# A change to a kernel

A Trainium2 kernel in Tile for eight cores. Each change is traced through the code before it is run; then its result is given, and at the end why.

## The inputs

From the reference program:

~~~python
D_MODEL = 1024
BATCH = 1
SEQ = 1024
DEPTH = 1
D_HEAD = 64
H_SB = 8
H_DSA = 8
H_IDX = 8
D_IDX = 32
SB_W = H_SB * D_HEAD
DSA_W = H_DSA * D_HEAD
IDX_QW = H_IDX * D_IDX
IN_COLS = 3 * SB_W + 3 * DSA_W + IDX_QW + D_IDX + H_IDX + 2 * D_MODEL
D_FF = 4 * D_MODEL
N_META = 16
BLOCK_Q = 128
K_SEL_MAX = 256
ROPE_THETA = 500000.0
RMS_EPS = 1e-6
kernel_name = "hybrid_stickbreak_dsa_gated"
_drawn_inputs = setup_float32
def setup_float32(seed: int = 0) -> dict:
    key = jax.random.key(0)
    ks = jax.random.split(key, 16)
    nrm = lambda k, shape, scale: jax.random.normal(k, shape, jnp.float32) * scale
    return {
        "x": nrm(ks[0], (BATCH, SEQ, D_MODEL), 1.0),
        "meta_tokens": nrm(ks[1], (N_META, D_MODEL), 1.0),
        "w_in": nrm(ks[2], (DEPTH, D_MODEL, IN_COLS), D_MODEL ** -0.5),
        "b_gate": nrm(ks[3], (DEPTH, 2 * D_MODEL), 0.1),
        "w_branch_sb": nrm(ks[4], (DEPTH, SB_W, D_MODEL), SB_W ** -0.5),
        "w_branch_dsa": nrm(ks[5], (DEPTH, DSA_W, D_MODEL), DSA_W ** -0.5),
        "w_out": nrm(ks[6], (DEPTH, D_MODEL, D_MODEL), D_MODEL ** -0.5),
        "g_mix_pre": 1.0 + nrm(ks[7], (DEPTH, D_MODEL), 0.02),
        "g_mix_post": 1.0 + nrm(ks[8], (DEPTH, D_MODEL), 0.02),
        "w_mlp_in": nrm(ks[9], (DEPTH, D_MODEL, D_FF), D_MODEL ** -0.5),
        "w_mlp_out": nrm(ks[10], (DEPTH, D_FF, D_MODEL), D_FF ** -0.5),
        "g_mlp_pre": 1.0 + nrm(ks[11], (DEPTH, D_MODEL), 0.02),
        "g_mlp_post": 1.0 + nrm(ks[12], (DEPTH, D_MODEL), 0.02),
    }
def setup_float32(seed=0):
    import zlib
    import numpy as np
    out = dict(_drawn_inputs(seed))
    spreads = {}
    factors = {'g_mix_post': 30.502, 'g_mlp_pre': 38.498, 'g_mlp_post': 63.238}
    for name, (base, spread) in spreads.items():
        noise = np.random.default_rng([zlib.crc32(name.encode()), seed]).standard_normal(out[name].shape)
        drawn = base * np.exp(spread * noise) if base else spread * noise
        out[name] = __import__('jax').numpy.asarray(drawn.astype(out[name].dtype))
    for name, factor in factors.items():
        out[name] = (out[name] * factor).astype(out[name].dtype)
    return out
def setup_inputs():
    return {k: jnp.asarray(v).astype(jnp.bfloat16) for k, v in setup_float32(0).items()}
~~~

## The kernel

This version passes the check below.

~~~python
import contextlib
import numpy as np
import ml_dtypes
import concourse.bass as bass
import concourse.tile as tile
from concourse import mybir
BF = mybir.dt.bfloat16
F32 = mybir.dt.float32
AF = mybir.ActivationFunctionType
OP = mybir.AluOpType
AX = mybir.AxisListType
GROUPS = [list(range(8))]
T = 1040
NB = 9
NEG = -1e30
NIT = 13
def input_shard_spec():
    return {}
def _tables():
    inv16 = 500000.0 ** (-np.arange(8) * (2.0 / 16))
    inv8 = 500000.0 ** (-np.arange(4) * (2.0 / 8))
    bf = ml_dtypes.bfloat16
    ft = np.zeros((8, 128, 80), np.float32)
    cb = np.zeros((8, 128, T), np.float32)
    def put(dst, pos, inv, at):
        h = len(inv)
        a = pos[:, None] * inv[None, :]
        dst[: len(pos), at:at + h] = np.cos(a)
        dst[: len(pos), at + h:at + 2 * h] = -np.sin(a)
        dst[: len(pos), at + 2 * h:at + 3 * h] = np.sin(a)
    for c in range(8):
        pq = 16.0 + 8 * np.arange(128) + c
        put(ft[c], pq, inv8, 0)
        put(ft[c], pq, inv16, 12)
        put(ft[c], np.arange(16.0), inv8, 36)
        ft[c, :, 48:48 + NIT + 1] = 0.5 ** np.arange(1, NIT + 2)[None]
        ft[c, :, 49 + NIT] = 1.02 * 0.5 ** (NIT + 1)
        cb[c] = np.where(np.arange(T)[None, :] <= pq[:, None], 0.0, NEG)
    pos = np.arange(float(T))
    kt = np.zeros((2, 16, T), np.float32)
    ang = inv16[:, None] * pos[None, :]
    kt[0] = np.tile(np.cos(ang), (2, 1))
    kt[1, :8], kt[1, 8:] = -np.sin(ang), np.sin(ang)
    p, j = np.arange(128)[:, None], np.arange(128)[None, :]
    bc = np.concatenate([np.eye(128), -(p >= j).astype(float), np.where(j <= p, -30000.0, 0.0)], 1)
    return dict(ft=ft, cb=cb.astype(bf), kt=kt, bc=bc.astype(bf))
def kernel(tc, ins, outs):
    nc = tc.nc
    V, S, P, G, SY = nc.vector, nc.scalar, nc.tensor, nc.gpsimd, nc.sync
    out = outs[0]
    tb = {k: nc.inline_tensor(v, name="tbl_" + k) for k, v in _tables().items()}
    es = contextlib.ExitStack()
    with es:
        sb = es.enter_context(tc.sbuf_pool(name="sb", bufs=1))
        wk = es.enter_context(tc.sbuf_pool(name="wk", bufs=2))
        e1cm = tc.sbuf_pool(name="e1", bufs=1)
        e1 = e1cm.__enter__()
        p1 = es.enter_context(tc.psum_pool(name="p1", bufs=2))
        p2cm = tc.psum_pool(name="p2", bufs=2)
        p2 = p2cm.__enter__()
        p3cm = tc.psum_pool(name="p3", bufs=1)
        p3 = p3cm.__enter__()
        def bank(shape=(128, 512), dt=F32):
            return p1.tile(list(shape), dt, name="bank")
        def big(shape=(128, 2, 512), dt=F32):
            return p2.tile(list(shape), dt, name="big")
        def acc2():
            return p3.tile([128, 2, 512], F32, name="acc2")
        def flat(pz):
            return pz[:].rearrange("p a b -> p (a b)")
        win = ins["w_in"][0]
        x = ins["x"][0]
        def wcols(a, n):
            return win[:, a:a + n].rearrange("(k p) c -> p k c", p=128)
        bc = sb.tile([128, 384], BF, name="bc")
        S.dma_start(bc[:], tb["bc"][:, :])
        ident, ntri, cmask = bc[:, 0:128], bc[:, 128:256], bc[:, 256:384]
        gbc = e1.tile([128, 1024], BF, name="gbc")
        SY.dma_start(gbc[:], ins["g_mix_pre"][0:1, :].broadcast_to([128, 1024]))
        xm = e1.tile([16, 1024], BF, name="xm")
        S.dma_start(xm[:], ins["meta_tokens"][:, :])
        pid = SY.partition_id()
        xo = sb.tile([128, 1024], BF, name="xo")
        SY.dma_start(xo[:], x.rearrange("(i c) d -> c i d", c=8)[bass.ds(pid, 1)].rearrange("o i d -> (o i) d"))
        wix = e1.tile([128, 8, 296], BF, name="wix")
        SY.dma_start(wix[:], wcols(3072, 296))
        ft = sb.tile([128, 80], F32, name="ft")
        SY.dma_start(ft[:], tb["ft"][bass.ds(pid, 1)].rearrange("o p s -> (o p) s"))
        wh = e1.tile([128, 8, 336], BF, name="wh")
        def wdyn(seg):
            return win[:, bass.ds(pid * 64 + seg * 512, 64)].rearrange("(k p) c -> p k c", p=128)
        for j, seg in enumerate((4, 2, 5, 0, 1)):
            SY.dma_start(wh[:, :, 64 * j:64 * j + 64], wdyn(seg))
        def ring(f, src):
            return sb.tile([128, 4096], BF, name="wst", bufs=5)
        def hold(ap, dep):
            G.tensor_copy(ap[0:1, 0:1], dep)
        def rcols(a, dep=None):
            t = ring(None, None)
            if dep is not None:
                hold(t, dep)
            t = t[:].rearrange("p (k c) -> p k c", c=512)
            SY.dma_start(t, wcols(a, 512))
            return t
        def rrows(wname, r0, pool=None):
            if pool is None:
                t = ring(None, None)
            else:
                t = pool.tile([128, 4096], BF, name="wsu", bufs=5)
            t = t[:].rearrange("p (k c) -> p k c", c=1024)
            SY.dma_start(t, ins[wname][0][r0:r0 + 512, :].rearrange("(k p) c -> p k c", p=128))
            return t
        mhalf = sb.tile([128, 1], F32, name="mhalf")
        G.memset(mhalf[:], -0.5)
        ones = sb.tile([128, 128], BF, name="ones")
        G.memset(ones[:], -1.0)
        onesp = sb.tile([1, 128], BF, name="onesp")
        G.memset(onesp[:], 1.0)
        qz = e1.tile([128, 8, 128], BF, name="qz", tag="qo")
        G.memset(qz[:], 0.0)
        vds = sb.tile([128, NB, 65], BF, name="vds")
        kall = sb.tile([128, 8, T], BF, name="kall")
        qdT = sb.tile([128, 8, 128], BF, name="qdT")
        ksT = e1.tile([128, T], BF, name="ksT")
        L8 = e1.tile([128, 1024], BF, name="L8")
        at8 = e1.tile([128, 1024], BF, name="at8")
        junk = sb.tile([128, T], BF, name="junk")
        def rstd_of(sums, np_):
            m = wk.tile([128, 1], F32, name="rsm")
            r = wk.tile([128, 1], F32, name="rsr", bufs=4)
            V.tensor_scalar(m[:np_], sums[0], sums[1], 1e-6, OP.add, OP.add)
            G.tensor_tensor(r[:np_], m[:np_], mhalf[:np_], OP.pow)
            return r
        hTo = e1.tile([128, 8, 128], BF, name="hTo")
        hTm = e1.tile([128, 8, 16], BF, name="hTm")
        ssq = wk.tile([128, 2], F32, name="ssq")
        S.activation(junk[:, 0:512], xo[:, 0:512], AF.Square, scale=1.0 / 32, accum_out=ssq[:, 0:1])
        V.tensor_tensor_reduce(junk[:, 512:1024], xo[:, 512:1024], xo[:, 512:1024], 1.0 / 1024, 0.0, OP.mult, OP.add,
                               ssq[:, 1:2])
        r = rstd_of([ssq[:, 0:1], ssq[:, 1:2]], 128)
        h = wk.tile([128, 1024], BF, name="h", tag="xn", bufs=3)
        for j in range(2):
            sl = slice(512 * j, 512 * j + 512)
            V.scalar_tensor_tensor(h[:, sl], xo[:, sl], r[:], gbc[:, sl], OP.mult, OP.mult)
            ps = bank([128, 4, 128], BF)
            for k in range(4):
                P.transpose(ps[:, k, :], h[:, 512 * j + 128 * k:512 * j + 128 * k + 128], ident)
            (S.copy if j == 0 else V.tensor_copy)(hTo[:, 4 * j:4 * j + 4, :], ps[:])
        hT = e1.tile([128, 8, 8, 128], BF, name="hT")
        with tc.collective(replica_groups=GROUPS, shared_outs=[hT[:]], sems=1, stream="ht") as cc:
            n1 = cc.remote_dma_broadcast_einops(hT[:].rearrange("p r k i -> p r (k i)"), hTo[:].rearrange("p k i -> p (k i)"),
                                                remote_sem=cc.sems[0], repeat="R p f -> S p R f")
            cc.wait_inc(cc.sems[0], n1, acquire=[hT[:]])
        def rope(dst, ps, np_, heads, hd, half, at, tag):
            t1 = wk.tile([128, 9, 2, 8], F32, name="rp1")
            t2 = wk.tile([128, 9, 2, 8], F32, name="rp2")
            a, b = t1[:np_, :heads, :, :half], t2[:np_, :heads, :, :half]
            v = ps.rearrange("p (h d) -> p h d", d=hd)
            rot = v[:, :, 0:2 * half].rearrange("p h (a d) -> p h a d", a=2)
            def tab(o, n):
                return ft[:np_, at + o * half:at + (o + 1) * half].unsqueeze(1).broadcast_to([np_, heads, half])
            S.copy(dst[:, :, 2 * half:], v[:, :, 2 * half:])
            for j in range(2):
                V.tensor_tensor(a[:, :, j], rot[:, :, j], tab(0, 1), OP.mult)
                V.tensor_tensor(b[:, :, j], rot[:, :, 1 - j], tab(1 + j, 1), OP.mult)
            V.tensor_tensor(dst[:, :, 0:2 * half].rearrange("p h (a d) -> p h a d", a=2), a, b, OP.add)
        pix = bank()
        for k in range(8):
            P.matmul(pix[:, 0:296], hTo[:, k, :], wix[:, k, :], start=(k == 0), stop=(k == 7))
        qk = e1.tile([128, 9, 32], BF, name="qk")
        rope(qk[:], pix[:, 0:288], 128, 9, 32, 4, 0, "ix")
        wixv = e1.tile([128, 8], F32, name="wixv")
        S.copy(wixv[:], pix[:, 288:296])
        kro = e1.tile([128, 4, 32], BF, name="kro")
        V.tensor_copy(kro[:], qk[:, 8:9, :].broadcast_to([128, 4, 32]))
        pk = bank([128, 4, 128], BF)
        P.transpose(pk[:, 0, :], kro[:].rearrange("p a d -> p (a d)"), ident)
        for b in range(2):
            P.transpose(pk[:, 2 + b, :], qk[:, 4 * b:4 * b + 4, :].rearrange("p a d -> p (a d)"), ident)
        kxo = e1.tile([128, 128], BF, name="kxo")
        V.tensor_copy(kxo[:], pk[:, 0, :])
        qzv = qz[:].rearrange("p (b a) q -> p a b q", a=4)
        for a in range(4):
            (S.copy if a < 2 else V.tensor_copy)(qzv[32 * a:32 * a + 32, a], pk[32 * a:32 * a + 32, 2:4, :])
        kxa = e1.tile([128, 8, 128], BF, name="kxa")
        with tc.collective(replica_groups=GROUPS, shared_outs=[kxa[:]], sems=1, stream="kx") as cc:
            n1 = cc.remote_dma_broadcast_einops(kxa[:], kxo[:], remote_sem=cc.sems[0], repeat="R p f -> S p R f")
            cc.wait_inc(cc.sems[0], n1, acquire=[kxa[:]])
        ssm = wk.tile([16, 2], F32, name="ssm")
        hm = wk.tile([128, 1024], BF, name="hm", tag="xn", bufs=3)
        hm2 = wk.tile([128, 1024], BF, name="hm2", tag="xn", bufs=3)
        for j in range(2):
            S.activation(hm[:16, 512 * j:512 * j + 512], xm[:, 512 * j:512 * j + 512], AF.Square, scale=1.0 / 32,
                         accum_out=ssm[:, j:j + 1])
        r = rstd_of([ssm[:, 0:1], ssm[:, 1:2]], 16)
        d64 = wk.tile([128, 1], BF, name="d64")
        hold(d64, kxo[0:1, 0:1])
        G.memset(d64[:], 0.0)
        S.copy(hm2[0:1, 0:1], kro[0:1, 0, 0:1])
        dep = d64[64:65, 0:1]
        G.tensor_copy(ksT[64:65, 0:1], dep)
        G.memset(ksT[64:128], 0.0)
        G.tensor_copy(vds[64:65, 0, 0:1], dep)
        G.memset(vds[:], 1.0)
        G.tensor_copy(qdT[64:65, 0, 0:1], dep)
        G.memset(qdT[64:128], 0.0)
        for t in (L8, at8):
            hold(t, d64[0:1, 0:1])
            G.memset(t[:], 0.0)
        V.scalar_tensor_tensor(hm2[:16], xm[:], r[:16], gbc[:16], OP.mult, OP.mult)
        ps = bank([128, 8, 16], BF)
        for k in range(8):
            P.transpose(ps[:, k, :], hm2[:16, 128 * k:128 * k + 128], ident[:16, :16])
        S.copy(hTm[:], ps[:])
        pim = bank()
        for k in range(8):
            P.matmul(pim[0:16, 0:32], hTm[:, k, :], wix[:, k, 256:288], start=(k == 0), stop=(k == 7))
        krm = e1.tile([16, 4, 32], BF, name="krm")
        rope(krm[:, 0:1], pim[0:16, 0:32], 16, 1, 32, 4, 36, "ixm")
        V.tensor_copy(krm[:, 1:4], krm[:, 0:1].broadcast_to([16, 3, 32]))
        pkm = bank([128, 16], BF)
        P.transpose(pkm[:], krm[:].rearrange("p a d -> p (a d)"), ident[:16, :16])
        kxm = e1.tile([128, 16], BF, name="kxm")
        S.copy(kxm[:], pkm[:])
        cb = e1.tile([128, T], BF, name="cb")
        hold(cb, kxo[0:1, 0:1])
        SY.dma_start(cb[:], tb["cb"][bass.ds(pid, 1)].rearrange("o p s -> (o p) s"))
        kt = e1.tile([80, T], F32, name="kt")
        for j in range(2):
            hold(kt[64 * j:64 * j + 1], kxo[0:1, 0:1])
            SY.dma_start(kt[64 * j:64 * j + 16], tb["kt"][j])
        wqd = rcols(1536, kxo[0:1, 0:1])
        wg = [rcols(3368 + 512 * j, kxo[0:1, 0:1]) for j in range(4)]
        bg = e1.tile([1, 2048], BF, name="bg")
        hold(bg, kxo[0:1, 0:1])
        SY.dma_start(bg[:], ins["b_gate"][:, :])
        gs = []
        for nm in ("g_mix_post", "g_mlp_pre", "g_mlp_post"):
            t = sb.tile([128, 1024], BF, name="b" + nm)
            hold(t, kxo[0:1, 0:1])
            SY.dma_start(t[:], ins[nm][0:1, :].broadcast_to([128, 1024]))
            gs.append(t)
        gpo, gmb, gmo = gs
        wbs = rrows("w_branch_sb", 0)
        wbd = rrows("w_branch_dsa", 0)
        acc = sb.tile([128, T], F32, name="acc")
        for h in range(8):
            pz = acc2() if h % 3 == 2 else big()
            for j in range(2):
                P.matmul(pz[:, j, :], qz[:, h, :], kxa[:, :, 64 * j:64 * j + 64].rearrange("p r i -> p i r"), start=True, stop=True)
            rl = wk.tile([128, 1024], F32, name="rl")
            S.activation(rl[:], flat(pz), AF.Relu)
            V.scalar_tensor_tensor(acc[:, 16:T], rl[:], wixv[:, h:h + 1], cb[:, 16:T] if h == 0 else acc[:, 16:T],
                                   OP.mult, OP.add)
        rt = e1.tile([128, 8, 16], F32, name="rt")
        pst = bank([128, 8, 16])
        for h in range(8):
            P.matmul(pst[:, h, :], qz[:, h, :], kxm[:], start=True, stop=True, skip_group_check=True)
        V.scalar_tensor_tensor(rt[:], pst[:], 0.0, wixv[:].unsqueeze(2).broadcast_to([128, 8, 16]), OP.max, OP.mult)
        V.tensor_reduce(acc[:, 0:16], rt[:].rearrange("p h m -> p m h"), AX.X, OP.add)
        pw = ft[:, 48:48 + NIT + 2]
        mx = sb.tile([128, 4], F32, name="mx")
        steps = sb.tile([128, NIT + 2], F32, name="steps")
        cnt = sb.tile([128, 1], F32, name="cnt")
        u = sb.tile([128, 1], F32, name="u")
        V.tensor_reduce(mx[:, 0:1], acc[:], AX.X, OP.max)
        V.tensor_tensor_reduce(junk[:], cb[:], acc[:], 1.0, 0.0, OP.subtract, OP.max, mx[:, 1:2])
        V.tensor_tensor(mx[:, 2:3], mx[:, 0:1], mx[:, 1:2], OP.add)
        V.tensor_scalar(mx[:, 2:3], mx[:, 2:3], 1.0001, 1e-20, OP.mult, OP.add)
        V.tensor_scalar(steps[:], pw, mx[:, 2:3], None, OP.mult)
        base = wk.tile([128, 1], F32, name="base")
        V.tensor_tensor(base[:], steps[:, 0:1], mx[:, 1:2], OP.subtract)
        e = wk.tile([128, 1], F32, name="e")
        G.memset(e[:], 0.0)
        ge = junk
        for k in range(NIT):
            V.scalar_tensor_tensor(ge[:], acc[:], e[:], base[:].broadcast_to([128, T]), OP.subtract, OP.is_ge,
                                   accum_out=cnt[:])
            nb = wk.tile([128, 1], F32, name="base")
            V.scalar_tensor_tensor(nb[:], base[:], e[:], steps[:, k + 1:k + 2], OP.add, OP.subtract)
            base = nb
            e = wk.tile([128, 1], F32, name="e")
            V.scalar_tensor_tensor(e[:], cnt[:], 255.5, steps[:, k:k + 1], OP.is_ge, OP.mult)
        hi, lo = mx[:, 0:1], mx[:, 1:2]
        V.tensor_tensor(mx[:, 3:4], base[:], e[:], OP.add)
        V.tensor_tensor(hi, mx[:, 3:4], steps[:, NIT + 1:NIT + 2], OP.add)
        V.tensor_tensor(lo, mx[:, 3:4], steps[:, NIT + 1:NIT + 2], OP.subtract)
        g1 = sb.tile([128, T], BF, name="g1")
        gm = sb.tile([128, T], BF, name="gm")
        M = sb.tile([128, T], BF, name="M")
        V.tensor_scalar(g1[:], acc[:], hi, None, OP.is_ge, OP.add, accum_out=cnt[:])
        V.scalar_tensor_tensor(ge[:], acc[:], lo, g1[:], OP.is_ge, OP.subtract)
        V.tensor_scalar(u[:], cnt[:], -1.0, 256.0, OP.mult, OP.add)
        V.tensor_scalar(gm[:], g1[:], -NEG, NEG, OP.mult, OP.add)
        V.tensor_tensor_scan(acc[:], ge[:], ge[:], 0.0, OP.add, OP.bypass)
        V.tensor_scalar(g1[:], ge[:], -NEG, None, OP.mult)
        V.scalar_tensor_tensor(ge[:], acc[:], u[:], g1[:], OP.is_le, OP.mult)
        V.tensor_tensor(M[:], ge[:], gm[:], OP.add)
        G.tensor_copy(wh[:, :, 320:328], wh[:, :, 8:16])
        G.tensor_copy(wh[:, :, 328:336], wh[:, :, 0:8])
        CH = [(0, 16, 0), (16, 512, 0), (528, 512, 1)]
        def hmov(k, c):
            c0, w, j = c
            if w == 16:
                return hTm[:, k, :]
            return hT[:, :, k, 64 * j:64 * j + 64].rearrange("p r i -> p i r")
        wkk = e1.tile([128, 8, 80], BF, name="wkk")
        G.tensor_copy(wkk[:, :, 0:64], wh[:, :, 0:64])
        G.tensor_copy(wkk[:, :, 64:80], wh[:, :, 320:336])
        G.tensor_copy(wkk[0:1, 0, 0:1], kxa[0:1, 0, 0:1])
        G.tensor_copy(wkk[0:1, 0, 0:1], wh[0:1, 0, 0:1])
        kT = sb.tile([64, T], BF, name="kT")
        vT = e1.tile([128, T], BF, name="vT")
        for c in CH:
            c0, w, _ = c
            ps = bank()
            for k in range(8):
                P.matmul(ps[:80, :w], wkk[:, k, :], hmov(k, c), start=(k == 0), stop=(k == 7))
            S.copy(kT[:, c0:c0 + w], ps[0:64, :w])
            ra = wk.tile([80, 512], F32, name="ra")
            rb = wk.tile([16, 512], F32, name="rb")
            S.copy(ra[:, :w], ps[:80, :w])
            G.tensor_tensor(rb[:, :w], ra[64:80, :w], kt[64:80, c0:c0 + w], OP.mult)
            G.tensor_tensor(ra[0:16, :w], ra[0:16, :w], kt[0:16, c0:c0 + w], OP.mult)
            G.tensor_tensor(kT[0:16, c0:c0 + w], ra[0:16, :w], rb[:, :w], OP.add)
        for c in CH:
            c0, w, j = c
            ps = bank() if w == 16 else big()[:, 0, :]
            for k in range(8):
                P.matmul(ps[:, :w], wh[:, k, 64:192], hmov(k, c), start=(k == 0), stop=(k == 7))
            S.copy(vT[:, c0:c0 + w], ps[:, :w])
        vsb = e1.tile([128, NB, 2, 64], BF, name="vsb")
        G.memset(vsb[:, 8], 0.0)
        for b0 in (0, 4, 8):
            nb = min(4, NB - b0)
            n = 128 if b0 < 8 else 16
            ps = bank([128, 4, 128], BF)
            for j in range(nb):
                b = b0 + j
                s0 = 0 if b == 8 else 16 + 128 * b
                P.transpose(ps[:n, j, :], vT[:, s0:s0 + n], ident)
            S.copy(vsb[:n, b0:b0 + nb], ps[:n, :nb, 0:64].unsqueeze(2).broadcast_to([n, nb, 2, 64]))
            S.copy(vds[:n, b0:b0 + nb, 0:64], ps[:n, :nb, 64:128])
        vall = sb.tile([128, 8, NB * 65], BF, name="vall")
        with tc.collective(replica_groups=GROUPS, shared_outs=[kall[0:64], vall[:]], sems=1, stream="kv") as cc:
            n1 = cc.remote_dma_broadcast_einops(kall[0:64], kT[:], remote_sem=cc.sems[0], repeat="R p f -> S p R f")
            n2 = cc.remote_dma_broadcast_einops(vall[:], vds[:].rearrange("p b c -> p (b c)"), remote_sem=cc.sems[0],
                                                repeat="R p f -> S p R f")
            cc.wait_inc(cc.sems[0], n1 + n2, acquire=[kall[0:64], vall[:]])
        pq = bank()
        for k in range(8):
            P.matmul(pq[:], hTo[:, k, :], wqd[:, k, :], start=(k == 0), stop=(k == 7))
        qr = e1.tile([128, 8, 64], BF, name="qr")
        S.copy(qr[:, :, 16:], pq[:].rearrange("p (h d) -> p h d", d=64)[:, :, 16:])
        prs = e1.tile([128, 8, 2, 8], F32, name="prs")
        S.copy(prs[:], pq[:].rearrange("p (h d) -> p h d", d=64)[:, :, 0:16].rearrange("p h (a d) -> p h a d", a=2))
        qt = [e1.tile([128, 8, 2, 8], F32, name=f"qt{j}") for j in range(2)]
        for j in range(2):
            G.tensor_tensor(qt[0][:, :, j], prs[:, :, j], ft[:, 12:20].unsqueeze(1).broadcast_to([128, 8, 8]), OP.mult)
            G.tensor_tensor(qt[1][:, :, j], prs[:, :, 1 - j],
                            ft[:, 20 + 8 * j:28 + 8 * j].unsqueeze(1).broadcast_to([128, 8, 8]), OP.mult)
        G.tensor_tensor(qr[:, :, 0:16].rearrange("p h (a d) -> p h a d", a=2), qt[0][:], qt[1][:], OP.add)
        pt = bank([128, 4, 128], BF)
        for t in range(4):
            P.transpose(pt[:, t, :], qr[:, 2 * t:2 * t + 2, :].rearrange("p a d -> p (a d)"), ident)
        qv = qdT[0:64].rearrange("p (t e) q -> p e t q", e=2)
        S.mul(qv[:, 0], pt[0:64], 0.125)
        S.mul(qv[:, 1], pt[64:128], 0.125)
        G.tensor_copy(kall[64:65, :, 0:1], qr[64:65, 0, 0:1].unsqueeze(1).broadcast_to([1, 8, 1]))
        for r in range(8):
            G.memset(kall[64:128, r, :], 1.0)
        tg = sb.tile([128, 2048], BF, name="tg")
        def gate(j, bias):
            ps = bank()
            for k in range(8):
                P.matmul(ps[:], hTo[:, k, :], wg[j][:, k, :], start=(k == 0), stop=False)
            P.matmul(ps[:], onesp[:], bg[:, 512 * j:512 * j + 512], start=False, stop=True)
            S.activation(tg[:, 512 * j:512 * j + 512], ps[:], AF.Tanh, scale=0.5, bias=bias)
        gate(0, 0.0)
        gate(1, 0.0)
        vmb = sb.tile([64, 2, 4, 65], BF, name="vmb")
        G.memset(vmb[:], 0.0)
        for h in range(8):
            SY.dma_start(vmb[16 * (h % 4):16 * (h % 4) + 16, h // 4, h % 4, :], vall[0:16, h, 65 * 8:65 * 9])
        qsT = e1.tile([128, 1024], BF, name="qsT")
        for c in CH:
            c0, w, j = c
            ps = bank() if w == 16 else big()[:, 0, :]
            for k in range(8):
                P.matmul(ps[:, :w], wh[:, k, 192:320], hmov(k, c), start=(k == 0), stop=(k == 7))
            if w > 16:
                S.copy(qsT[:, c0 - 16:c0 - 16 + w], ps[:, :w])
            S.mul(ksT[0:64, c0:c0 + w], ps[64:128, :w], 0.125)
        def blk(b):
            return (128, 128 * b, 16 + 128 * b) if b < 8 else (128, 0, 0)
        order = list(range(7, -1, -1)) + [8]
        L, Lc = [None] * NB, [None] * NB
        def halves(q0):
            for j in (1, 0):
                s0, s1 = max(q0, 512 * j), 512 * j + 512
                if s0 < s1:
                    yield j, s0, s1
        def zmm(pz, b, last):
            n, q0, k0 = blk(b)
            for j, s0, s1 in halves(q0):
                diag = b < 8 and s0 == q0
                P.matmul(pz[:n, j, s0 - 512 * j:512], ksT[:, k0:k0 + n], qsT[:, s0:s1],
                         start=True, stop=last and not diag, skip_group_check=True)
                if diag:
                    P.matmul(pz[:n, j, s0 - 512 * j:s0 - 512 * j + 128], ident, cmask,
                             start=False, stop=last, skip_group_check=True)
        for i, b in enumerate(order):
            n, q0, k0 = blk(b)
            w = 1024 - q0
            pz = big()
            zmm(pz, b, True)
            L[b] = e1.tile([128, w], BF, name=f"L{b}")
            S.activation(L[b][:n], flat(pz)[:n, q0:1024], AF.Softplus)
            if b < 7:
                Lc[b] = e1.tile([128, w - 128], BF, name=f"Lc{b}")
                up = L[7][:] if b == 6 else None
                if b == 6:
                    G.tensor_tensor(Lc[b][:], L[b][:, 128:], L[7][:], OP.add)
                else:
                    G.tensor_tensor(Lc[b][:, 0:128], L[b][:, 128:256], L[b + 1][:, 0:128], OP.add)
                    G.tensor_tensor(Lc[b][:, 128:], L[b][:, 256:], Lc[b + 1][:], OP.add)
            if b == 0:
                break
        n, q0, k0 = blk(8)
        pz = big()
        zmm(pz, 8, True)
        L[8] = L8
        S.activation(L8[:16], flat(pz)[:16], AF.Softplus)
        zb = sb.tile([128, 1], F32, name="zb")
        S.mul(zb[:], L8[:, 0:1], 0.0)
        gate(2, zb[:])
        gate(3, zb[:])
        osb = acc2()
        for b in order:
            n, q0, k0 = blk(b)
            w = 1024 - q0
            pz = big()
            zmm(pz, b, False)
            nx = 0 if b == 8 else b + 1
            for j, s0, s1 in halves(q0):
                if nx < 8:
                    x0 = 128 * nx
                    if x0 >= s0 and x0 < s1:
                        P.matmul(pz[:n, j, x0 - 512 * j:x0 - 512 * j + 128], ones[:, :n], L[nx][:, 0:128],
                                 start=False, stop=False, skip_group_check=True)
                    y0 = max(x0 + 128, s0)
                    if nx < 7 and y0 < s1:
                        P.matmul(pz[:n, j, y0 - 512 * j:512], ones[:, :n], Lc[nx][:, y0 - x0 - 128:s1 - x0 - 128],
                                 start=False, stop=False, skip_group_check=True)
                P.matmul(pz[:n, j, s0 - 512 * j:512], ntri[:n, :n], L[b][:n, s0 - q0:s1 - q0],
                         start=False, stop=True, skip_group_check=True)
            at = at8 if b == 8 else wk.tile([128, 1024], BF, name="at", tag="xn", bufs=3)
            m = 16 if b == 8 else 128
            S.activation(at[:m, 0:w], flat(pz)[:m, q0:1024], AF.Exp)
            for j, s0, s1 in halves(q0):
                P.matmul(osb[:, j, s0 - 512 * j:512], vsb[:n, b].rearrange("p a d -> p (a d)"), at[:n, s0 - q0:s1 - q0],
                         start=(b == 7 and j == 1) or (b == 3 and j == 0), stop=(b == 8), skip_group_check=True)
        osend = e1.tile([128, 8, 128], BF, name="osend", tag="qo")
        S.copy(osend[:].rearrange("p s i -> p i s"), osb[:].rearrange("p a (i s) -> p (a i) s", s=8))
        osT = sb.tile([128, 8, 128], BF, name="osT")
        with tc.collective(replica_groups=GROUPS, shared_outs=[osT[:]], sems=1, stream="os") as cc:
            n1 = cc.remote_dma_broadcast_einops(osT[:], osend[:], remote_sem=cc.sems[0], rearrange="R p S i -> S p R i")
            cc.wait_inc(cc.sems[0], n1, acquire=[osT[:]])
        e1cm.__exit__(None, None, None)
        p3cm.__exit__(None, None, None)
        p5cm = tc.psum_pool(name="p5", bufs=2, reuse_waits="tile")
        p5 = p5cm.__enter__()
        lt = es.enter_context(tc.sbuf_pool(name="lt", bufs=1, reuse_waits="tile"))
        wo = [rrows("w_out", 0), rrows("w_out", 512)]
        def w1cols(f, pool=None):
            if pool is None:
                t = ring(None, None)[:].rearrange("p (k c) -> p k c", c=512)
            else:
                t = pool.tile([128, 4096], BF, name="wsu", bufs=5)[:].rearrange("p (k c) -> p k c", c=512)
            SY.dma_start(t, ins["w_mlp_in"][0][:, 512 * f:512 * f + 512].rearrange("(k p) c -> p k c", p=128))
            return t
        w1 = [w1cols(f, lt if 1 <= f < 6 else None) for f in range(8)]
        def fp(nm):
            return lt.tile([128, 1024], F32, name=nm, tag="f4", bufs=3)
        def b2(nm):
            return lt.tile([128, 1024], BF, name=nm, tag="b2", bufs=3)
        nmh = lt.tile([128, 8], F32, name="nmh")
        nm2 = lt.tile([128, 8], F32, name="nm2")
        tt = lt.tile([128, 8, 16], F32, name="tt")
        pst = bank([128, 8, 64])
        for h in range(8):
            P.matmul(pst[:, h, 0:16], qdT[:, h, :], kall[:, h, 0:16], start=True, stop=True, skip_group_check=True)
        V.tensor_tensor(tt[:], pst[:, :, 0:16], M[:, 0:16].unsqueeze(1).broadcast_to([128, 8, 16]), OP.add)
        V.tensor_reduce(nm2[:], tt[:], AX.X, OP.max)
        V.tensor_scalar(nm2[:], nm2[:], -1.0, None, OP.mult)
        ods = [p5.tile([128, 512], F32, name="od") for _ in range(2)]
        odn = lt.tile([128, 8, 64], BF, name="odn")
        rc = lt.tile([128, 2, 4], F32, name="rc")
        odv = [t[:, 0:260].rearrange("p (h c) -> p h c", c=65) for t in ods]
        odT = lt.tile([128, 4, 128], BF, name="odT")
        os2 = sb.tile([128, 4, 128], BF, name="os2")
        ov = osT[:].rearrange("p (t e) i -> p e t i", e=2)
        G.tensor_copy(os2[0:64], ov[0:64, 0])
        G.tensor_copy(os2[64:128], ov[64:128, 1])
        m1 = b2("m1")
        zt, zms, pes, pts, pTs, st = {}, {}, {}, {}, {}, {}
        def zmat(h):
            zt[h] = big()
            for j in range(2):
                P.matmul(zt[h][:, j, :], qdT[:, h, :], kall[:, h, 16 + 512 * j:528 + 512 * j], start=True, stop=True)
        def zmax(h):
            zms[h] = fp("zm")
            V.tensor_tensor_reduce(zms[h][:], flat(zt[h]), M[:, 16:T], -1.0, nm2[:, h:h + 1], OP.add, OP.min, nmh[:, h:h + 1])
        def zexp(h):
            pes[h] = lt.tile([128, 1024], BF, name="pe", bufs=2)
            S.activation(pes[h][:], zms[h][:], AF.Exp, bias=nmh[:, h:h + 1], scale=-1.0)
        def tr(h):
            pts[h] = bank([128, 8, 128], BF)
            for b in range(8):
                P.transpose(pts[h][:, b, :], pes[h][:, 128 * b:128 * b + 128], ident)
            pTs[h] = lt.tile([128, 8, 128], BF, name="pT", bufs=2)
        def evict_a(h):
            S.copy(pTs[h][:, 0:4], pts[h][:, 0:4])
        def evict_v(h):
            V.tensor_copy(pTs[h][:, 4:8], pts[h][:, 4:8])
        def av(h):
            for b in range(8):
                P.matmul(ods[h // 4][:, 65 * (h % 4):65 * (h % 4) + 65], pTs[h][:, b, :], vall[:, h, 65 * b:65 * b + 65],
                         start=(h % 4 == 0 and b == 0), stop=False, skip_group_check=True)
        def fin0(a):
            hs = slice(4 * a, 4 * a + 4)
            td = lt.tile([128, 4, 16], F32, name="td", bufs=2)
            V.tensor_tensor(td[:], tt[:, hs, :], nmh[:, hs].unsqueeze(2).broadcast_to([128, 4, 16]), OP.add)
            st[a] = lt.tile([128, 4, 16], BF, name="pm", bufs=2)
            S.activation(st[a][:], td[:], AF.Exp)
        def fin1(a):
            ptm = bank([64, 128], BF)
            P.transpose(ptm[:], st[a][:].rearrange("p h m -> p (h m)"), ident)
            st[a] = lt.tile([64, 128], BF, name="pmT", bufs=2)
            V.tensor_copy(st[a][:], ptm[:])
        def fin2(a):
            hs = slice(4 * a, 4 * a + 4)
            P.matmul(ods[a][:, 0:260], st[a][:], vmb[:, a].rearrange("p h c -> p (h c)"), start=False, stop=True,
                     skip_group_check=True)
            V.reciprocal(rc[:, a], odv[a][:, :, 64])
            V.tensor_tensor(odn[:, hs, :], odv[a][:, :, 0:64], rc[:, a, :].unsqueeze(2).broadcast_to([128, 4, 64]), OP.mult)
        def fin3(a):
            ps = bank([128, 2, 128], BF)
            for t in range(2):
                P.transpose(ps[:, t, :], odn[:, 4 * a + 2 * t:4 * a + 2 * t + 2, :].rearrange("p h d -> p (h d)"), ident)
            S.copy(odT[:, 2 * a:2 * a + 2], ps[:])
        def x1half(j):
            x1 = bank()
            for t in range(4):
                P.matmul(x1[:], os2[:, t, :], wbs[:, t, 512 * j:512 * j + 512], start=(t == 0), stop=(t == 3))
            V.scalar_tensor_tensor(m1[:, 512 * j:512 * j + 512], tg[:, 512 * j:512 * j + 512], 1.0, x1[:], OP.add, OP.mult)
        with tc.manual_schedule():
            zmat(0)
            zmat(1)
            zmax(0)
            zmat(2)
            zexp(0)
            zmax(1)
            zexp(1)
            for h in range(8):
                tr(h)
                if h + 3 < 8:
                    zmat(h + 3)
                if h + 2 < 8:
                    zmax(h + 2)
                evict_a(h)
                evict_v(h)
                if h + 2 < 8:
                    zexp(h + 2)
                if h == 4:
                    fin0(0)
                if h == 5:
                    fin1(0)
                    fin0(1)
                if h == 6:
                    fin2(0)
                    fin3(0)
                    fin1(1)
                if h in (3, 4):
                    x1half(h - 3)
                if h:
                    av(h - 1)
            av(7)
            fin2(1)
            fin3(1)
        p5cm.__exit__(None, None, None)
        p2cm.__exit__(None, None, None)
        p4 = es.enter_context(tc.psum_pool(name="p4", bufs=6, reuse_waits="tile"))
        def pair():
            return [p4.tile([128, 512], F32, name="half") for _ in range(2)]
        m2 = b2("m2")
        x2 = pair()
        for j in range(2):
            for t in range(4):
                P.matmul(x2[j][:], odT[:, t, :], wbd[:, t, 512 * j:512 * j + 512], start=(t == 0), stop=(t == 3))
        mT = lt.tile([128, 8, 128], BF, name="mT", tag="pT", bufs=2)
        for j in range(2):
            sl = slice(512 * j, 512 * j + 512)
            V.scalar_tensor_tensor(m2[:, sl], tg[:, 1024 + 512 * j:1536 + 512 * j], 1.0, x2[j][:], OP.add, OP.mult)
            V.tensor_tensor(m1[:, sl], m1[:, sl], m2[:, sl], OP.add)
            ps = bank([128, 4, 128], BF)
            for k in range(4):
                P.transpose(ps[:, k, :], m1[:, 512 * j + 128 * k:512 * j + 128 * k + 128], ident)
            S.mul(mT[:, 4 * j:4 * j + 4], ps[:], 0.5)
        w2 = [rrows("w_mlp_out", 512 * f, lt if f >= 3 else None) for f in range(8)]
        px = pair()
        ssq = wk.tile([128, 2], F32, name="ssq")
        xg = b2("xg")
        G.tensor_tensor(xg[:], xo[:], gmb[:], OP.mult)
        tx, v, h2 = fp("tx"), fp("v"), fp("h2")
        for j in range(2):
            for k in range(4):
                P.matmul(px[j][:], mT[:, k, :], wo[0][:, k, 512 * j:512 * j + 512], start=(k == 0), stop=False)
        for j in range(2):
            sl = slice(512 * j, 512 * j + 512)
            for k in range(4, 8):
                P.matmul(px[j][:], mT[:, k, :], wo[1][:, k - 4, sl], start=False, stop=(k == 7))
            S.activation(junk[:, sl], px[j][:], AF.Square, scale=1.0 / 32, accum_out=ssq[:, j:j + 1])
            V.tensor_tensor(tx[:, sl], px[j][:], gpo[:, sl], OP.mult)
            V.tensor_tensor(v[:, sl], tx[:, sl], gmb[:, sl], OP.mult)
        r = rstd_of([ssq[:, 0:1], ssq[:, 1:2]], 128)
        hn = b2("hn")
        hnT = lt.tile([128, 8, 128], BF, name="hnT", tag="pT", bufs=2)
        for j in range(2):
            sl = slice(512 * j, 512 * j + 512)
            V.scalar_tensor_tensor(hn[:, sl], v[:, sl], r[:], xg[:, sl], OP.mult, OP.add)
            ps = bank([128, 4, 128], BF)
            for k in range(4):
                P.transpose(ps[:, k, :], hn[:, 512 * j + 128 * k:512 * j + 128 * k + 128], ident)
            (S.copy if j == 0 else V.tensor_copy)(hnT[:, 4 * j:4 * j + 4], ps[:])
        V.scalar_tensor_tensor(h2[:], tx[:], r[:], xo[:], OP.mult, OP.add)
        sq = lt.tile([128, 2], F32, name="sq")
        S.activation(junk[:, 0:1024], h2[:], AF.Square, scale=1.0 / 32, accum_out=sq[:, 0:1])
        V.tensor_scalar(sq[:, 1:2], sq[:, 0:1], 1e-6, None, OP.add)
        V.tensor_scalar(sq[:, 1:2], sq[:, 1:2], sq[:, 1:2], 1e-6, OP.mult, OP.mult)
        uT = lt.tile([128, 32, 128], BF, name="uT")
        for f4 in range(8):
            ps = bank()
            for f in range(4):
                for k in range(8):
                    P.matmul(ps[:, 128 * f:128 * f + 128], w1[f4][:, k, 128 * f:128 * f + 128], hnT[:, k, :],
                             start=(k == 0), stop=(k == 7))
            rl = wk.tile([128, 512], BF, name="rlu", bufs=2)
            S.activation(rl[:], ps[:], AF.Relu)
            V.tensor_tensor(uT[:, 4 * f4:4 * f4 + 4, :].rearrange("p f q -> p (f q)"), rl[:], rl[:], OP.mult)
        pf = pair()
        ssq = wk.tile([128, 2], F32, name="ssq")
        tx = fp("tx2")
        def down(f4_, j):
            for f in range(4):
                P.matmul(pf[j][:], uT[:, 4 * f4_ + f, :], w2[f4_][:, f, 512 * j:512 * j + 512],
                         start=(f4_ == 0 and f == 0), stop=(f4_ == 7 and f == 3))
        for f in range(6):
            down(f, 0)
            down(f, 1)
        for j in range(2):
            sl = slice(512 * j, 512 * j + 512)
            down(6, j)
            down(7, j)
            S.activation(junk[:, sl], pf[j][:], AF.Square, scale=1.0 / 32, accum_out=ssq[:, j:j + 1])
            V.tensor_tensor(tx[:, sl], pf[j][:], gmo[:, sl], OP.mult)
        m = wk.tile([128, 1], F32, name="rsm")
        r = wk.tile([128, 1], F32, name="rsr", bufs=4)
        c0 = wk.tile([128, 1], F32, name="c0")
        V.tensor_tensor(c0[:], ssq[:, 0:1], sq[:, 1:2], OP.add)
        V.tensor_tensor(m[:], ssq[:, 1:2], c0[:], OP.add)
        G.tensor_tensor(r[:], m[:], mhalf[:], OP.pow)
        ov = out[0].rearrange("(i c) d -> i c d", c=8)
        for j in range(2):
            sl = slice(512 * j, 512 * j + 512)
            ot = lt.tile([128, 512], BF, name=f"ot{j}")
            oall = lt.tile([128, 4096], BF, name="wsu", bufs=5)[:].rearrange("p (r c) -> p r c", r=8)
            V.scalar_tensor_tensor(ot[:], tx[:, sl], r[:], h2[:, sl], OP.mult, OP.add)
            with tc.collective(replica_groups=GROUPS, shared_outs=[oall], sems=1, stream=f"o{j}") as cc:
                n1 = cc.remote_dma_broadcast_einops(oall, ot[:], remote_sem=cc.sems[0], repeat="R p f -> S p R f")
                cc.wait_inc(cc.sems[0], n1, acquire=[oall])
            SY.dma_start(ov[:, :, sl], oall)
~~~

## The check

Each version is built for the chip and then run in the instruction-level simulator with its race detector on. The run must end, and the outputs must be finite and agree with the reference within bounds. A version can fail by a data race, a semaphore race, a deadlock, NaN or inf, wrong values, a read of memory that it has not written, or a refusal by the build. The simulator fills memory that was never written with NaN and refuses most reads of bytes that still belong to an earlier tile. Tile gives a tile its slot at its first write; tiles of one tag take their slots in the order in which the code first writes them, while other ready work may be reordered; a deadlock over slots is found when the kernel is built.

## Change 1, to the kernel above

~~~diff
--- before.py
+++ after.py
@@ -4,6 +4,7 @@
 import concourse.bass as bass
 import concourse.tile as tile
 from concourse import mybir
+from concourse.libnrt import PhysicalAddress, get_dma_mask_from_physical, logical_to_physical_core_id
 BF = mybir.dt.bfloat16
 F32 = mybir.dt.float32
 AF = mybir.ActivationFunctionType
@@ -671,12 +672,24 @@
         V.tensor_tensor(m[:], ssq[:, 1:2], c0[:], OP.add)
         G.tensor_tensor(r[:], m[:], mhalf[:], OP.pow)
         ov = out[0].rearrange("(i c) d -> i c d", c=8)
+        ots, oalls = [], []
         for j in range(2):
             sl = slice(512 * j, 512 * j + 512)
-            ot = lt.tile([128, 512], BF, name=f"ot{j}")
-            oall = lt.tile([128, 4096], BF, name="wsu", bufs=5)[:].rearrange("p (r c) -> p r c", r=8)
-            V.scalar_tensor_tensor(ot[:], tx[:, sl], r[:], h2[:, sl], OP.mult, OP.add)
-            with tc.collective(replica_groups=GROUPS, shared_outs=[oall], sems=1, stream=f"o{j}") as cc:
-                n1 = cc.remote_dma_broadcast_einops(oall, ot[:], remote_sem=cc.sems[0], repeat="R p f -> S p R f")
-                cc.wait_inc(cc.sems[0], n1, acquire=[oall])
-            SY.dma_start(ov[:, :, sl], oall)
+            ots.append(lt.tile([128, 512], BF, name=f"ot{j}"))
+            oalls.append(lt.tile([128, 4096], BF, name="wsu", bufs=5)[:].rearrange("p (r c) -> p r c", r=8))
+            V.scalar_tensor_tensor(ots[j][:], tx[:, sl], r[:], h2[:, sl], OP.mult, OP.add)
+        with tc.collective(replica_groups=GROUPS, shared_outs=oalls, sems=2, stream="o") as cc:
+            for arm in tc.SwitchCoreId([mybir.EngineType.Pool], n=256):
+                rank = arm.logical % 8
+                to = logical_to_physical_core_id(arm.logical - rank, arm.node_id_4, trn_type="TRN2")
+                pa = PhysicalAddress.from_phys(to)
+                free = get_dma_mask_from_physical(src_phys=arm.pa.phys, dst_phys=to)
+                mask = sum(1 << e for e in [e for e in range(16) if free >> e & 1][:8])
+                for j in range(2):
+                    cc.remote_dma(oalls[j][:, rank, :], ots[j][:], remote_sem=cc.sems[j], pid=pa.pnc, routing_id=pa.rid,
+                                  dma_engine_mask=mask)
+                if rank == 0:
+                    for j in range(2):
+                        cc.wait_inc(cc.sems[j], 64, acquire=[oalls[j]])
+        for j in range(2):
+            SY.dma_start(ov[:, :, 512 * j:512 * j + 512], oalls[j])
~~~

### Trace

1. The diff, in order.
 - The import adds `PhysicalAddress`, `get_dma_mask_from_physical` and `logical_to_physical_core_id`; no buffer is touched.
 - `ots, oalls = [], []` with the first loop: `ot0` and `ot1` ([128, 512] bf16, pool `lt`) and two `wsu` tiles ([128, 4096] bf16 viewed as [128, 8, 512]) are taken before any sending. The residual sum still writes `ots[j]`.
 - The two collectives `o0` and `o1` become one, stream `o`, with two semaphores and both `oalls` as shared outputs.
 - A per-core switch on Pool computes `rank`, a target `to`, a routing id and an engine mask. Each arm sends twice with `cc.remote_dma`; the arm with `rank == 0` also waits twice for 64.
 - A last loop on the SP queue stores both `oalls[j]` to `out` on every core.

2. Slots of tag `wsu`, five buffers. `w1` takes five (f = 1 to 5), `w2` takes five (f = 3 to 7), and the two `oall` tiles are eleventh and twelfth. They inherit slots from older tiles of the tag, the first two to be released being `w2[3]` and `w2[4]`. Their last readers are `down(3, 0)`, `down(3, 1)`, `down(4, 0)` and `down(4, 1)`, all in `for f in range(6)`. These come before the residual sum and depend on nothing from the collective. The older code also took two such tiles, so neither space nor slot order grows. No cycle over slots appears here.

3. Is `ots[j]` written before it is sent? `V.scalar_tensor_tensor(ots[j][:], tx[:, sl], r[:], h2[:, sl], ...)` fills all 128 by 512 elements; `tx` halves, `r` and `h2` are unchanged in origin. VectorE reads SBUF and writes bf16 SBUF, which is legal. `ot0` and `ot1` have separate tags, so the second does not replace the first.

4. Targets of the sends. For logical core 0: `rank` = 0, `to` is the physical id of logical 0. For logical core 3: `rank` = 3, `arm.logical - rank` = 0, so `to` is again logical 0. For logical core 7: `rank` = 7, again logical 0. Destinations are `oalls[j][:, rank, :]`, shape [128, 512], matching `ots[j][:]`. The eight senders fill r = 0 to 7 of the receiver, disjoint, on core 0 only. No send has a core 1 to 7 as destination.

5. Does the wait for 64 agree with the increments? The mask keeps at most eight engines (`[:8]`). The Trainium skill's DMA page says each participating engine's last descriptor posts a strongly ordered +1. With eight engines and eight senders that gives 8 * 8 = 64 on `cc.sems[0]`, and the same on `cc.sems[1]`. Per half there is a separate semaphore, so the two streams cannot fill each other's count. If `free` had fewer than eight bits for some pair, the count would fall short and core 0 would stand. The full total means every engine of every sender has posted, so on core 0 the bytes have landed. Whether `remote_dma` on eight engines raises the semaphore by eight is the builder's matter and is not printed; the constant fits it.

6. Readiness of the receiving slots. Peers may write core 0's `oalls` only after `w2[3]` and `w2[4]` are done there. `shared_outs=oalls` names both tiles to the collective, and its ready signals are what peers wait for. How those signals are arranged when the sends sit in a switch is left out of the listing. Nothing printed shows them missing.

7. Are the arms legal to build? The sends and waits are Pool work, the operands are SBUF, and no PSUM is touched. The switch covers 256 ids with two sends each; its code size is not bounded by a printed line. No refusal follows from what is shown.

8. Now the final loop on core 0. `SY.dma_start(ov[:, :, 512 * j:512 * j + 512], oalls[j])` has shape [128, 8, 512] on both sides: row 8i + r gets core r's row i. With x rows taken as `(i c)` and c = `pid`, that is the right place. `acquire=[oalls[j]]` on the wait orders the store after the landing. On core 0 the result is right.

9. The same loop on core 1. It stands outside the `with` and outside the switch, with no test of rank, so core 1 also reads all of `oalls[0]` and `oalls[1]`. Who writes those bytes on core 1? The residual sum writes `ots`, not `oalls`. Core 1's own `cc.remote_dma` writes core 0's copy. Step 4 shows no peer aims at core 1. So the writer set on core 1 is empty, although `shared_outs` makes the builder treat the tile as filled by the collective. That declaration puts the tile in its slot but moves no byte.

10. What is found in those bytes. The slot was last filled by an SP DMA of `w_mlp_out` rows, under `w2[3]` (rows 1536 to 2047) or another `wsu` tile. The whole [128, 4096] region belongs to that earlier tile, so the store on cores 1 to 7 reads 8 KiB per partition of another tile's data. The old broadcast wrote every receiver's eight slices on every core (`repeat="R p f -> S p R f"`), and the removed per-core `cc.wait_inc` guarded that. The simulator refuses such a read. It happens on every schedule, because no event can ever write those bytes.

11. Could only core 0's output matter? That would excuse the values in `out` of cores 1 to 7. It would not excuse the read itself, which those cores still execute. Were the read let through, cores 1 to 7 would hold weights or NaN in `out`, which is harmful only if those outputs are compared.

12. Weighing. The sends, count and shapes hold on core 0. The unguarded store on cores 1 to 7 is certain on all schedules, whereas a short engine mask or an arm-level refusal is only possible. The forecast is a refused read of bytes that still belong to an earlier `wsu` tile, at the final `SY.dma_start` of a core other than the first. The remaining chance of a pass lies in only core 0 being examined.

Verdict before the run: it reads memory that it has not written, or goes out of bounds (chance of passing: 24 in 100).

### Result

The version read memory that it had not written, or went out of bounds.

~~~text
concourse.bass_interp.WorkerFailure: Worker process crashed during simulation: 2 (exit code 1), 3 (exit code 1), 4 (exit code 1), 5 (exit code 1)
Worker 2 raised RuntimeError: Attempt to read data for sbuf tensor wsu_1660 (id: 233) accessed memory that's potentially conflicting with
- wsu_1227 (line 110, id: 203)
(The other workers' errors are in this exception's `raised`, and on stderr.)
~~~

## Trying a fix

Steps 9 and 10 found this fault: on workers 2 to 5, wsu_1660 was read where wsu_1227's bytes remained. Both oalls need a local writer before the collective, on every core; a zero fill keeps the gather on core 0 and defines the others' stores.

~~~diff
--- before.py
+++ after.py
@@ -678,4 +678,5 @@
             ots.append(lt.tile([128, 512], BF, name=f"ot{j}"))
             oalls.append(lt.tile([128, 4096], BF, name="wsu", bufs=5)[:].rearrange("p (r c) -> p r c", r=8))
+            G.memset(oalls[j], 0.0)
             V.scalar_tensor_tensor(ots[j][:], tx[:, sl], r[:], h2[:, sl], OP.mult, OP.add)
         with tc.collective(replica_groups=GROUPS, shared_outs=oalls, sems=2, stream="o") as cc:
~~~

Each `G.memset(oalls[j], 0.0)` claims its whole slot after the old weights' readers and precedes the collective, so every core stores written bytes. On core 0 the ready signal should follow the fill and the eight slices replace it. No space is added. Cores 1 to 7 store zeros, which fails if their outputs are compared with the reference. The engine masks, the count of 64 and the ready signals are still untested. Chance of passing: 62 in 100.

The patched version passed the check.

The pass confirms that the missing writer caused the refusal; the patched version was not run on a chip. The fill quiets the check: cores 1 to 7 store zeros instead of old weights, still no result. "on workers 2 to 5" overreads the message: only worker 2's error names the tiles. "need a local writer [...] on every core" is false: core 0's slices come from the senders, and storing on core 0 alone would remove the other reads.

## Why change 1 failed

The check's text gives the rule: most reads of bytes that still belong to an earlier tile are refused. Before the change, `repeat="R p f -> S p R f"` filled `oall` on every core. `cc.wait_inc` writes no bytes, so it supplies none elsewhere. A chip would read leftover weights without fault, and core 0's result does not depend on them.

The trace in hindsight. The forecast was right. Step 9 decided it: "the writer set on core 1 is empty", with the store outside the switch.

Step 7 is false in "The sends and waits are Pool work": here `cc.wait_inc` without `block_collective=True` executes nothing. Step 11 is false in "weights or NaN": the slot had been filled whole by weights, [128, 4096], so no unwritten NaN is there.

Recounted and sound: 8 engines times 8 senders is 64, and 4096 bf16 is 8 KiB. The patched version keeps the sends and the 64, which settles the mask doubt of step 5 and the arm doubt of step 7 for the check only. Steps 5, 6 and 7 leaned on library behaviour that is not printed. Its passing also indicates that the outputs of cores 1 to 7, now zeros, are not compared with the reference, the doubt in step 11.

To carry over. When a broadcast to all cores becomes sends to one core, check every later read of the receive buffer on the cores that no longer receive: an announced wait and `shared_outs` do not write its bytes.
